# A change to a kernel

A Trainium2 kernel in Tile. Each change is traced through the code before it is run; then its result is given, and at the end why.

## The inputs

From the reference program:

~~~python
D_MODEL = 1024
BATCH = 1
SEQ = 1024
DEPTH = 1
GRID_W = 64
CTX_LEN = 256
N_HEADS_NA = 8
HEAD_DIM_NA = 64
WIN_H = 8
WIN_W = 16
NA_QCOLS = 16
NA_KCOLS = 32
N_HEADS_MLA = 8
MLA_Q_RANK = 768
MLA_KV_RANK = 256
MLA_NOPE_DIM = 64
MLA_ROPE_DIM = 32
MLA_V_DIM = 64
D_FF = 2816
ROPE_BASE = 10000.0
RMS_EPS = 1e-6
ATTN_QBLOCK = 128
N_MOD = 9
HALF_STEP = 0.5
NA_WIDTH = N_HEADS_NA * HEAD_DIM_NA
MLA_QK_DIM = MLA_NOPE_DIM + MLA_ROPE_DIM
IN_SPLITS = (NA_WIDTH, 2 * NA_WIDTH, 3 * NA_WIDTH, 3 * NA_WIDTH + MLA_Q_RANK,
             3 * NA_WIDTH + MLA_Q_RANK + MLA_KV_RANK,
             3 * NA_WIDTH + MLA_Q_RANK + MLA_KV_RANK + MLA_ROPE_DIM)
IN_COLS = IN_SPLITS[-1] + 2 * D_MODEL
kernel_name = 'hybrid_natten_mla_macaron_block'
_drawn_inputs = setup_inputs
def setup_inputs(seed: int = 0) -> dict:
    key = jax.random.key(seed)
    ks = jax.random.split(key, 24)
    nrm = lambda k, shape, s: jax.random.normal(k, shape, jnp.float32) * s
    D = D_MODEL
    return {
        'x': nrm(ks[0], (BATCH, SEQ, D), 1.0),
        'c': nrm(ks[1], (BATCH, D), 1.0),
        'ctx': nrm(ks[2], (BATCH, CTX_LEN, D), 1.0),
        'c_ctx': nrm(ks[3], (D,), 1.0),
        'w_ada': nrm(ks[4], (DEPTH, D, N_MOD * D), 0.5 * D ** -0.5),
        'b_ada': nrm(ks[5], (DEPTH, N_MOD * D), 0.02),
        'norm_g': 1.0 + nrm(ks[6], (DEPTH, 6, D), 0.02),
        'ffn1_w1': nrm(ks[7], (DEPTH, D, D_FF), D ** -0.5),
        'ffn1_w3': nrm(ks[8], (DEPTH, D, D_FF), D ** -0.5),
        'ffn1_w2': nrm(ks[9], (DEPTH, D_FF, D), D_FF ** -0.5),
        'w_in': nrm(ks[10], (DEPTH, D, IN_COLS), D ** -0.5),
        'b_gate': nrm(ks[11], (DEPTH, 2 * D), 0.1),
        'g_q_lora': 1.0 + nrm(ks[12], (DEPTH, MLA_Q_RANK), 0.02),
        'g_kv_lora': 1.0 + nrm(ks[13], (DEPTH, MLA_KV_RANK), 0.02),
        'w_uq': nrm(ks[14], (DEPTH, MLA_Q_RANK, N_HEADS_MLA * MLA_QK_DIM), MLA_Q_RANK ** -0.5),
        'w_ukv': nrm(ks[15], (DEPTH, MLA_KV_RANK, N_HEADS_MLA * (MLA_NOPE_DIM + MLA_V_DIM)), MLA_KV_RANK ** -0.5),
        'rpb': nrm(ks[16], (DEPTH, N_HEADS_NA, 2 * WIN_H - 1, 2 * WIN_W - 1), 0.1),
        'w_o_na': nrm(ks[17], (DEPTH, NA_WIDTH, D), NA_WIDTH ** -0.5),
        'w_o_mla': nrm(ks[18], (DEPTH, N_HEADS_MLA * MLA_V_DIM, D), (N_HEADS_MLA * MLA_V_DIM) ** -0.5),
        'w_out': nrm(ks[19], (DEPTH, D, D), D ** -0.5),
        'ffn2_w1': nrm(ks[20], (DEPTH, D, D_FF), D ** -0.5),
        'ffn2_w3': nrm(ks[21], (DEPTH, D, D_FF), D ** -0.5),
        'ffn2_w2': nrm(ks[22], (DEPTH, D_FF, D), D_FF ** -0.5),
    }
def setup_inputs(seed=0):
    import zlib
    import numpy as np
    out = dict(_drawn_inputs(seed))
    spreads = {}
    factors = {'norm_g': 5.431, 'b_gate': 5.141, 'g_q_lora': 8.0, 'g_kv_lora': 8.0, 'rpb': 8.0}
    for name, (base, spread) in spreads.items():
        noise = np.random.default_rng([zlib.crc32(name.encode()), seed]).standard_normal(out[name].shape)
        drawn = base * np.exp(spread * noise) if base else spread * noise
        out[name] = jnp.asarray(drawn.astype(out[name].dtype))
    for name, factor in factors.items():
        out[name] = (out[name] * factor).astype(out[name].dtype)
    return out
~~~

## The kernel

This version passes the check below. Parts that the changes do not touch are left out, as marked.

~~~python
from contextlib import ExitStack
from itertools import chain
import concourse.bass as bass
import concourse.tile as tile
from concourse import mybir
from concourse._compat import with_exitstack
F32 = mybir.dt.float32
F32R = mybir.dt.float32r
BF16 = mybir.dt.bfloat16
AF = mybir.ActivationFunctionType
ALU = mybir.AluOpType
AX = mybir.AxisListType
P = 128
D = 1024
DFF = 2816
NF = DFF // P
NLAT = 1024
NCTX = 256
KD = D // P
# ... lines 20 to 27 left out
NP = NF // 2
# ... lines 29 to 36 left out
def hybrid_block(ctx: ExitStack, tc: tile.TileContext, a: dict, out: bass.AP):
# ... lines 38 to 49 left out
    def open_pool(key, name, bufs, side):
        pools[key] = tc.alloc_tile_pool(name=nm(name), bufs=bufs, side=side, reuse_waits="tile")
    def close_pools(*keys):
        for key in keys:
# ... lines 54 to 56 left out
    def V(dt=F32):
        return U(dt, "v")
    def W(dt=F32R):
        return pools["w"].tile([P, 1024], dt, tag="w", name=nm("w"))
    def T2(dt=F32, n=512):
        return pools["t"].tile([P, n], dt, tag="t", name=nm("t"))
    def ST(n=1):
        return sp.tile([P, n], F32, tag=f"st{n}", name=nm("st"))
    def DR(shape):
        n = nm("d")
        return dp.tile(shape, F32, tag=n, name=n)
    PBUFS = {"s": 3, "m": 3, "v": 2}
    def PB(tag):
        return ps.tile([P, 512], F32, tag=tag, name=nm("b" + tag), bufs=PBUFS[tag])
    turn = [0]
    banks = ["ms"]
# ... lines 73 to 75 left out
    def const(name, shape, src=None, dt=F32):
# ... lines 77 to 81 left out
    open_group = [False]
# ... lines 83 to 86 left out
    class Engine:
        def __init__(self, e):
            self.e = e
# ... lines 90 to 92 left out
    def ld(dst, src):
        for x in [x for x in waiting if x[1].tensor.name == src.tensor.name]:
            waiting.remove(x)
            put(*x[1:])
        return put(dst, src)
    waiting = []
# ... lines 99 to 101 left out
    def store(dst, src, n=2):
        if clock[0] is None:
            return put(dst, src)
        waiting.append((clock[0] + n, dst, src))
    def flush(before=None):
        while waiting and (before is None or waiting[0][0] <= before):
            put(*waiting.pop(0)[1:])
# ... lines 109 to 111 left out
    vec, act, pool = Engine(nc.vector), Engine(nc.scalar), Engine(nc.gpsimd)
# ... lines 113 to 116 left out
    def mm3(o, s, m, start, stop):
        mmul(o, s[0], m[0], start=start, stop=False)
        mmul(o, s[0], m[1], start=False, stop=False)
        mmul(o, s[1], m[0], start=False, stop=stop)
    class Plan:
        def __init__(self):
            self.main, self.side = [], {}
        def step(self, *fs):
            self.main += fs
            return len(self.main)
        def spread(self, steps, first, last):
            for x, f in enumerate(steps):
                self.side.setdefault(first + x * (last - first) // len(steps), []).append(f)
        def run(self):
            for i, f in enumerate(self.main):
                clock[0] = i
                f()
                for g in self.side.pop(i, ()):
                    g()
                while deferred:
                    deferred.pop(0)()
                flush(i)
            assert not self.side
            clock[0] = None
            flush()
# ... lines 142 to 148 left out
        vec.tensor_tensor(lo, src, f32(hi), op=ALU.subtract)
        return hi, lo
    def split(src, n=512, key="u"):
        return split_to(*duo(n, key), src)
    def split2(src, key="u"):
        return split_to(U(F32R, key), U(F32R, key), src)
    def load(src, n=1024, key="u"):
        r = U(key=key)[:, :n]
        ld(r, src)
        return r
# ... lines 159 to 185 left out
    class Ada:
        def __init__(self, m):
            self.m = m
            self.bank = PB("v")
        def load(self, k):
            r = V()
            ld(r, a["wada"][k * P:(k + 1) * P, self.m * D:(self.m + 1) * D])
            return r
        def step(self, k, r):
            for g in range(4):
                mmul(self.bank[32 * g:32 * g + 32, :256], sc[:, k, :], r[:, g * 256:(g + 1) * 256],
                     start=(k == 0), stop=(k == KD - 1))
        def end(self):
            self.rows = T2()
            vec.tensor_copy(self.rows[:, :256], self.bank[:, :256])
            self.turn()
        def turn(self):
            rows = self.rows
            pt = PB("v").rearrange("p (t g c) -> p t g c", t=4, c=32)
# ... lines 205 to 207 left out
            for v in range(2):
                vec.tensor_tensor(mod[self.m][:, v, :].rearrange("p (g t) -> p g t", t=2),
                                  pt[:, 0:2, :, v].rearrange("p t g -> p g t"), b, op=ALU.add)
    class AdaSum(Ada):
        def __init__(self, m):
            self.m = m
            self.acc = [[T2() for _ in range(2)] for _ in range(2 if m < 5 else 1)]
        def load(self, k, h):
            self.r = getattr(self, "r", {})
            r = self.r[k, h] = T2()
            ld(r, a["wada"][k * P:(k + 1) * P, self.m * D + h * 512:self.m * D + (h + 1) * 512])
        def step(self, k, h):
            r = self.r.pop((k, h))
            for v, t in enumerate(self.acc):
                if k == 0:
                    vec.tensor_scalar(t[h], r, sc[:, k, v:v + 1], None, op0=ALU.mult)
                else:
                    vec.scalar_tensor_tensor(t[h], r, sc[:, k, v:v + 1], t[h], op0=ALU.mult, op1=ALU.add)
        def end(self):
            pb = PB("v")
            n = len(self.acc)
            for v, t in enumerate(self.acc):
                for k in range(KD):
                    mmul(pb[:, v * KD + k:v * KD + k + 1], t[k // 4][:, (k % 4) * P:(k % 4 + 1) * P], ones, True, True)
            for v in range(n):
                vec.tensor_tensor(mod[self.m][:, v, :], pb[:, v * KD:(v + 1) * KD], bada[:, self.m, :], op=ALU.add)
    cols = {}
    def ada_steps(ms):
        s = []
        cur = {}
        def step(m, k, h):
            if m not in cur:
                cur[m] = AdaSum(m)
            if k:
                cur[m].step(k - 1, h)
            if k < KD:
                cur[m].load(k, h)
        def end(m):
            cur[m].end()
            if m == 4:
                cols["a1"] = scale_col("a1", 4, 2, 2)
            if m == 7:
                cols["a2"] = scale_col("a2", 7, 4, 1)
        for m in ms:
            s += [lambda m=m, k=k, h=h: step(m, k, h) for k in range(KD + 1) for h in range(2)]
            s += [lambda: None] * 2 + [lambda m=m: end(m)]
        return s
    def scale_col(name, m, g, nv):
        t = const(name, [P, 2, KD])
        for v in range(nv):
            vec.scalar_tensor_tensor(t[:, v, :], mod[m][:, v, :], 1.0, ng[:, g, :], op0=ALU.add, op1=ALU.mult)
        return t
    def gate_col(m, g, v, weight):
# ... lines 261 to 270 stand in the diff
        return row
    def rstd(src, n):
        junk = T2(BF16, 1024)
        ss = ST()
        act.activation(junk[:, :n], src, AF.Square, accum_out=ss)
        r = ST()
        pool.tensor_scalar(ss, ss, 1.0 / n, EPS, op0=ALU.mult, op1=ALU.add)
        pool.tensor_tensor(r, ss, mhalf[:, 0:1], op=ALU.pow)
        return r
    def high_low(hi, lo, t, pb, bias, scale, own):
        act.activation(t, pb, AF.Identity, bias=bias, scale=scale)
        if own:
            act.activation(hi, pb, AF.Identity, bias=bias, scale=scale)
        else:
            vec.tensor_copy(hi, t)
        vec.tensor_tensor(lo, t, f32(hi), op=ALU.subtract)
    def turned_tiles(xs, k):
        pb = PA()
        for i, x in enumerate(xs):
# ... lines 290 to 293 left out
    class Planes:
        def __init__(self, keys):
            self.f, self.us, self.keys = {}, {}, keys
        def make(self, name):
            key = self.keys[name]
            us = [[U(F32R, key) for _ in range(2)] for _ in range(2)]
            self.us[name] = us
            self.f[name] = [[half(us[hl], k) for hl in range(2)] for k in range(4)]
        def fill0(self, xs, acol, scol, v):
            self.t1 = []
            def step(k):
                if k % 4 == 0:
                    self.make("a11" if k < 4 else "a12")
                if k % 2 == 0:
                    self.t1.append(U(key=self.keys["t1"]))
                pb = turned_tiles(xs, k)
                t = half(self.t1, k)
                high_low(*self.f["a11" if k < 4 else "a12"][k % 4], t, pb, scol[:, v, k:k + 1], acol[:, v, k:k + 1], k % 2)
            return [lambda k=k: step(k) for k in range(KD)]
        def fill1(self, xs, acol, scol, v, keep21=None):
            self.t2 = []
            def step(k):
                if k % 2 == 0:
                    self.t2.append(U(key=self.keys["t2"]))
                if k == 4:
                    self.make("a22")
                pb = turned_tiles(xs, k)
                t = half(self.t2, k)
                b, c = scol[:, v, k:k + 1], acol[:, v, k:k + 1]
                if k >= 4:
                    high_low(*self.f["a22"][k - 4], t, pb, b, c, k % 2)
                elif keep21 is None:
                    act.activation(t, pb, AF.Identity, bias=b, scale=c)
                else:
                    hi, lo = T2(F32R), T2(F32R)
                    high_low(hi, lo, t, pb, b, c, k % 2)
                    for s, x in enumerate((hi, lo)):
                        store(keep21[s, k // 2, :, (k % 2) * 512:(k % 2) * 512 + 512], f32(x))
            return [lambda k=k: step(k) for k in range(KD)]
        def sums(self):
            def parts(name, src):
                us = self.us[name] = [[], []]
                def one(x):
                    for hl in range(2):
                        us[hl].append(U(F32R, "u" if (name, x, hl) == self.keys.get("u") else self.keys[name]))
                    split_to(us[0][x], us[1][x], src()[x])
                    if x:
                        self.f[name] = [[half(us[hl], k) for hl in range(2)] for k in range(4)]
# ... lines 342 to 349 left out
    class Unit:
        def __init__(self, h, srcs, emit):
            self.h, self.srcs, self.emit = h, srcs, emit
            self.w, self.r = {}, {}
            self.led, self.fix = False, None
        def load(self, x, key="u"):
            if x < 2:
                self.r[x] = load(self.srcs[x], key=key)
            elif self.led:
                self.m1 = T2()
                ld(self.m1, self.md)
        def split(self, name, key="u"):
            b = {"11": (0, 0), "21": (0, 1), "12": (1, 0), "22": (1, 1)}
            if name in b:
                x, o = b[name]
                src = self.r[x][:, o * 512:(o + 1) * 512]
            else:
                src = self.t[int(name[1]) - 1]
            self.w[name] = split(src, key=key)
# ... lines 369 to 376 left out
        def all_steps(self):
            names = (() if self.led else ("11", "21")) + ("t2", "t1", "t3", "22", "t4")
            return [lambda n=n: self.split(n) for n in names]
        def before(self):
            first = {} if self.led else {"p7": lambda: self.split("11"), "p4": lambda: self.split("21")}
            return [("p5", lambda: self.sum(1)), ("p7", lambda: self.sum(2)), ("p7", lambda: self.split("t2")),
                    ("p3", lambda: self.split("t1")), ("p3", lambda: self.sum(3)), ("p4", lambda: self.split("t3"))] \
                + list(first.items())
        def within(self):
            return [("p6", lambda: self.sum(4)), ("p6", lambda: self.split("22")), ("p5", lambda: self.split("t4"))]
        def prod(self, bank, left, right, start, f=None):
            hi, lo = self.w[right]
            left = (f or self.h.f)[left]
            open_group[0] = True
            for k in range(4):
                c = slice(k * P, (k + 1) * P)
                mm3(bank, [hi[:, c], lo[:, c]], left[k], start and k == 0, k == 3)
            open_group[0] = False
        def first(self, f=None):
            self.x = PB("m")
            self.prod(self.x, "a11", "11", True, f)
            self.m1 = T2()
            act.copy(self.m1, self.x)
            if self.led:
                self.md = DR([P, 512])
                store(self.md, self.m1)
        def second(self, f=None, done=True):
            self.prod(self.x, "a12", "21", False, f)
            if done:
                self.emit(0, 0, self.x, True)
        def rest(self):
            def p6():
                self.y = PB("s")
                self.prod(self.y, "s2", "t2", True)
                if self.fix is not None:
                    vec.tensor_scalar(self.m1, self.m1, self.fix, None, op0=ALU.add)
                self.u2 = T2()
                vec.tensor_tensor(self.u2, self.y, self.m1, op=ALU.add)
            def p5():
                self.z = PB("v")
                self.prod(self.z, "s1", "t1", True)
                self.u3 = T2()
                vec.tensor_tensor(self.u3, self.z, self.m1, op=ALU.add)
            def p7():
                self.prod(self.y, "s3", "t3", False)
                vec.tensor_tensor(self.u3, self.u3, self.y, op=ALU.add)
                self.emit(1, 1, self.u3, False)
            def p3():
                self.prod(self.z, "s4", "22", False)
                vec.tensor_tensor(self.u2, self.u2, self.z, op=ALU.add)
                self.emit(1, 0, self.u2, False)
            def p4():
                self.prod(self.y, "a22", "t4", False)
                vec.tensor_tensor(self.m1, self.m1, self.y, op=ALU.add)
                self.emit(0, 1, self.m1, False)
            self.names = ["p6", "p5", "p7", "p3", "p4"] if self.led else ["first", "p6", "second", "p5", "p7", "p3", "p4"]
            p = dict(first=self.first, second=self.second, p6=p6, p5=p5, p7=p7, p3=p3, p4=p4)
            return [p[n] for n in self.names]
    def lead_main(units):
        main = []
        for x in range(0, len(units), 2):
            for u in units[x:x + 2]:
                u.led = True
            main += [u.first for u in units[x:x + 2]] + [u.second for u in units[x:x + 2]]
        return main
    def plan_leads(plan, units, n, ahead=0):
        at = len(plan.main)
        for x in range(0, n, 2):
            two = units[x:x + 2]
            o = at + 2 * x
            if x > ahead:
# ... lines 448 to 457 stand in the diff
            if i + 2 < len(units):
                plan.spread([lambda v=units[i + 2], x=x: v.load(x) for x in (2, 0, 1)], e - 3, e)
    def plan_first_rest(plan, units, early, first, last):
        plan.spread([lambda x=x: units[0].load(x) for x in range(2)], early, early + 1)
        plan.spread([lambda i=i: units[0].sum(i) for i in range(1, 5)], early + 2, early + 4)
        plan.spread(units[0].all_steps(), first, last)
        plan.spread([lambda: units[0].load(2)] + [lambda x=x: units[1].load(x) for x in (2, 0, 1)], last - 2, last)
    class Rows:
        def __init__(self):
            self.us = [[T2(F32R) for _ in range(4)] for _ in range(2)]
        def get(self, k, lo=0, n=NCTX):
            o = (k % 2) * NCTX + lo
            return [self.us[hl][k // 2][:, o:o + n] for hl in range(2)]
        def fill(self, xs, acol, scol):
            def step(k):
                pb = turned_tiles(xs, k)
                t = T2()[:, :NCTX]
                high_low(*self.get(k), t, pb[:, :NCTX], scol[:, 1, k:k + 1], acol[:, 1, k:k + 1], True)
            return [lambda k=k: step(k) for k in range(KD)]
    def residual_steps(y, r_src, grow, normal, dst=None, key="v", after=None):
        s = {}
        def zero():
            s["x"] = U(key=key)
            ld(s["x"], r_src)
        def one():
            s["r"] = rstd(y, D)
        def two():
            vec.scalar_tensor_tensor(y, y, s["r"], grow(), op0=ALU.mult, op1=ALU.mult)
            vec.tensor_tensor(y, y, s["x"], op=ALU.add)
            if after:
                after()
        def three():
            s["r"] = rstd(y, D)
        def four():
            x = s["x"] if after else y
            act.activation(x, y, AF.Copy, scale=s["r"])
            dst.append(x)
        return [zero, one, two] + ([three, four] if normal else [])
    def plan_chains(plan, at, slot, chains):
# ... lines 497 to 503 stand in the diff
            def emit1(i, ci, x, bank):
                s[i, ci] = T2() if bank else x
                act.activation(s[i, ci], x, AF.Silu)
# ... lines 507 to 513 stand in the diff
            pair_(p)
        return units
    lap = [0]
    def PD():
        lap[0] = (lap[0] + 1) % 8
        return PB("smvsmvsm"[lap[0]])
    class Down:
        def __init__(self, w2, gd, ys, fs):
            self.w2, self.gd, self.ys, self.fs = w2, gd, ys, fs
            self.w, self.g, self.c, self.r = {}, {}, {}, {}
        def loads(self, f, key="v"):
            self.r[f] = load(self.w2[f], key=key), load(self.gd[f], key=key)
        def steps(self, fs=None, key="v"):
            fs = fs or self.fs
            def one(f, e):
                self.w.setdefault(f, []).append(split(self.r[f][0][:, e * 512:(e + 1) * 512]))
            def two(f):
                self.g[f] = split2(self.r.pop(f)[1])
            s = []
            for f, after in zip(fs, fs[1:] + [None]):
                s += [lambda f=f: one(f, 0), lambda f=f: one(f, 1), lambda f=f: two(f)]
                if after is not None:
                    s[-2] = lambda f=f, n=after: (one(f, 1), self.loads(n, key))
            return s
        def tile(self, t, es=range(2)):
            ys, fs = self.ys, self.fs
            g = self.g if t < 8 else self.c
            c = slice((t % 8) * P, (t % 8 + 1) * P)
            if fs[0] == 0 and 0 in es:
                ys[t] = V()
            for e in es:
                o = slice(e * 512, (e + 1) * 512)
                pd = PD()
                for x, f in enumerate(fs):
                    mm3(pd, [y[:, c] for y in g[f]], self.w[f][e], x == 0, x == len(fs) - 1)
                if fs[0] == 0:
                    act.copy(ys[t][:, o], pd)
                else:
                    vec.tensor_tensor(ys[t][:, o], ys[t][:, o], pd, op=ALU.add)
    def groups(sizes):
        f, made = 0, []
        for n in sizes:
            made.append(list(range(f, f + n)))
            f += n
        return made
# ... lines 559 to 561 left out
        vec.tensor_scalar(x, x, r, None, op0=ALU.mult)
    def first_steps(ts, xs):
        def one(t):
            x = V()
            ld(x, xin(t))
            xs.append(x)
        return [lambda t=t: one(t) for t in ts]
    h1 = Planes(dict(a11="u", a12="u", a22="u", s1="v", s2="v", s3="v", s4="v", t1="u", t2="v"))
    gd = DR([NF, P, NLAT])
    units1 = up_units(h1, a["f1w1"], a["f1w3"], gd)
# ... lines 572 to 574 left out
    banks[0] = "ss"
    ld(bada, a["bada"])
    ld(ng, a["ng"])
    ad = Ada(1)
    w1 = [ad.load(k) for k in range(KD)]
    units1[0].load(0)
    units1[1].load(0)
# ... lines 582 to 593 left out
    h1.t1 = [U() for _ in range(4)]
    def scaled(k):
        pb = pb0[k] if k < 3 else turned_tiles(head, k)
        t = half(h1.t1, k)
        act.activation(t, pb, AF.Copy, scale=a0[:, 0, k:k + 1])
        hi, lo = Raw.f["a11" if k < 4 else "a12"][k % 4]
        (act.copy if k % 2 else vec.tensor_copy)(hi, t)
        vec.tensor_tensor(lo, t, f32(hi), op=ALU.subtract)
# ... lines 602 to 610 left out
        for _ in range(n):
# ... lines 612 to 616 left out
    led = {}
# ... lines 618 to 632 left out
    def shift_part(i):
        x, y = V(), T2()
        w = units1[i].r[0].rearrange("p (k c) -> p k c", k=KD)
        col = mod[0][:, 0, :].rearrange("p (k o) -> p k o", o=1).to_broadcast([P, KD, P])
# ... lines 637 to 643 left out
        pb = PB("v")
# ... lines 645 to 662 left out
    plan = Plan()
# ... lines 664 to 672 left out
    plan.spread([lambda u=u: u.load(0) for u in units1[2:4]] + [lambda: ada0_load(4)]
                + [lambda u=u: u.load(0) for u in units1[4:6]], 0, 1)
    plan.spread(first_steps(range(4, 8), xs1) + [small_consts], 1, 2)
    plan.spread([lambda: units1[1].split("21")], 0, 1)
    plan.spread([lambda u=u, n=n: u.split(n) for n in ("11", "21") for u in units1[2:4]], 1, 4)
    plan.spread([lambda: ada0_step(range(4, 8)), lambda: ad0[0].end()], 2, 3)
    plan.spread([lambda x=x: shift_planes(range(x, x + 2)) for x in range(0, 8, 2)], 3, 7)
    plan.spread([lambda u=u, n=n: u.split(n) for n in ("11", "21") for u in units1[4:6]], 6, 8)
    o = len(plan.main)
    plan_leads(plan, units1[RAW:], LEAD1 - RAW, 1)
    plan.spread([lambda i=i: shift_part(i) for i in range(RAW)], o, o + 8)
    plan.spread([shift_cols], o + 9, o + 10)
    plan.spread([lambda: shift_led(0), lambda: shift_led(1)], o + 10, o + 12)
    plan.spread([lambda i=i: normal(xs1[i]) for i in range(4)], o + 1, o + 5)
# ... lines 687 to 691 left out
        banks[0] = "ms"
# ... lines 693 to 698 left out
    gs = groups((2,) * 9 + (4,))
    ys = {}
# ... lines 701 to 705 left out
    steps = []
# ... lines 707 to 730 left out
    plan.spread(downs[0].steps(key="u"), o - 7, o)
# ... lines 732 to 735 left out
    for i, d in enumerate(downs):
        last = i == len(downs) - 1
        o = len(plan.main)
        if last:
            for t in [8, 9] + list(range(8)):
                pos[t] = len(plan.main) + 1
                plan.step(*[lambda d=d, t=t, e=e: d.tile(t, (e,)) for e in range(2)])
        else:
            order = ([None] * 4 + list(range(10)) if i == len(downs) - 2 else
                     [0, 1, 2, 3, 4, None, 5, None, 6, None, 7, None, None, 8, 9])
            for t in order:
# ... lines 747 to 750 left out
                else:
                    plan.step(lambda d=d, t=t: d.tile(t))
# ... lines 753 to 766 left out
        plan.spread([lambda f=f, w=w: ctx_load(f, w)], q - 2, q - 1)
        q1 = ctx_at[x - 1][0] if x else ctx_at[0][0] - 2
        plan.spread([lambda f=f, w=w, e=e: ctx_split(f, w, e) for e in range(2)], q, max(q + 1, q1))
# ... lines 770 to 774 left out
    plan.spread([lambda v=v: gcol.update({v: gate_col(2, 1, v, 0.5)}) for v in range(2)], pos[8] - 4, pos[8] - 3)
# ... lines 776 to 780 left out
    def chain1(t):
        ci = 0 if t < 4 else 1 if t < 8 else 2
        dst = (x1s[t * P:(t + 1) * P, :] if t < 8 else None)
        made = []
# ... lines 785 to 789 left out
        def run(x):
            get()[x]()
            if t >= 8 and x == 4:
                store(xcs[(t - 8) * P:(t - 7) * P, :], ready[2][t - 8])
# ... lines 794 to 803 left out
        t, hi, lo = T2() if bank else x, T2(F32R), T2(F32R)
# ... lines 805 to 815 left out
        hi, lo = T2(F32R)[:, :n], T2(F32R)[:, :n]
# ... lines 817 to 833 left out
    plan.spread([lambda u=u: u.load(0, "v") for u in punits[:2]], o - 6, o - 4)
    plan.spread([lambda u=u, n=n: u.split(n, "t") for n in ("11", "21") for u in punits[:2]], o - 3, o)
    def lead_banks():
        banks[0] = "ss"
    plan.spread([lead_banks], pos[3] + 3, pos[3] + 4)
    plan.spread([lambda k=k: fill0s()[k]() for k in range(KD)], pos[3] + 5, o + 1)
# ... lines 840 to 850 left out
    plan.spread([lambda k=k: fill1s()[k]() for k in range(KD)], o + 4, o + 12)
# ... lines 852 to 858 left out
        k21t.extend([[V(F32R) for _ in range(2)] for _ in range(2)])
# ... lines 860 to 885 left out
    class Set:
        def __init__(self, src, n, key, raw):
            self.src, self.n, self.key, self.raw = src, n, key, raw
            self.w, self.r = [], {}
        def load(self, j):
            if self.raw == "t":
                for k in range(2):
                    self.r[j, k] = T2()
                    ld(self.r[j, k], self.src[j][:, k * 512:(k + 1) * 512])
                return
            r = load(self.src[j], 2 * self.n, self.raw)
            for k in range(2):
                self.r[j, k] = r[:, k * self.n:(k + 1) * self.n]
        def loads(self):
            return [lambda j=j: self.load(j) for j in range(2)]
        def steps(self):
            def one(k):
                self.w.append(split(self.r.pop((k // 2, k % 2)), self.n, self.key))
                if k % 2 and k // 2 + 2 < KD // 2:
                    self.load(k // 2 + 2)
            return [lambda k=k: one(k) for k in range(KD)]
        def product(self, t, o=0):
            pb = PA()[:, :self.n - o]
            for k in range(KD):
                mm3(pb, htok(t, k), [x[:, o:] for x in self.w[k]], k == 0, k == KD - 1)
            return pb
    def lat_tile(s, c, t):
        o = 64 if t >= 8 else 0
        pb = s.product(t, o)
# ... lines 915 to 925 left out
        pb = s.product(t)
# ... lines 927 to 942 left out
        pb = PB("m")
# ... lines 944 to 968 left out
    def rotate(x, cc, ss, nh):
        t1 = T2()
        t2 = T2()
# ... lines 972 to 974 left out
        vec.tensor_tensor(v1, x, bc(cc), op=ALU.mult)
# ... lines 976 to 979 left out
        vec.tensor_tensor(x, v1, v2, op=ALU.add)
    def rotate_keys():
        t1, t2 = [T2()[:, :256].rearrange("p (t c) -> p t c", t=8) for _ in range(2)]
        x, cc, ss = kr[:, 0:8, :], rope[:, :, 0:32], rope[:, :, 32:64]
        vec.tensor_tensor(t1, x, cc, op=ALU.mult)
# ... lines 985 to 988 left out
        vec.tensor_tensor(x, t1, t2, op=ALU.add)
# ... lines 990 to 995 left out
    def spill(pb, rows, n, dst, c0, scale=1.0):
        hi, lo = T2(F32R), T2(F32R)
# ... lines 998 to 1008 left out
    def latent_steps(ci, lat, src, n):
        ts = list(tiles_of(ci))
        m = 2 if n <= 256 else 1
        def loads():
            for i in range(0, len(ts), m):
                x = T2() if m == 2 else V()
                for e, t in enumerate(ts[i:i + m]):
                    lat[t] = x[:, e * n:(e + 1) * n]
                    ld(lat[t], src[t * P:(t + 1) * P, :])
        def one(t):
            r = rstd(lat[t], n)
            vec.tensor_scalar(lat[t], lat[t], r, None, op0=ALU.mult)
# ... lines 1021 to 1035 left out
    class NaHead:
        def loads(self, h):
# ... lines 1038 to 1112 left out
        pb = PA()
# ... lines 1114 to 1117 left out
    def raw_load(key, src, n=1024):
# ... lines 1119 to 1139 left out
    plan.spread([f for ci in (2, 0, 1) for f in lat[ci, "c"][0]], o, o + 1)
    plan.spread([f for ci in (2, 0, 1) for f in lat[ci, "c"][1]], o + 1, o + 4)
    plan.spread([lambda k=k: raw_load(("kv", k), a["wukv"][k]) for k in range(2)], o, o + 1)
    plan.spread([lambda k=k: wukv.append(kv_weight(k)) for k in range(2)], o + 2, o + 4)
    plan.spread(lat[0, "q"][0], o + 3, o + 4)
    plan.spread([f for ci in (2, 0, 1) for f in calls(latent_cols(ci, 6, 8, ck, "u", ckv[ci]), 2)], o + 4, o + 7)
    plan.spread(lat[0, "q"][1], o + 5, o + 7)
    plan.spread([lambda i=i: raw_load(("k", i), a["winT"][4 + i]) for i in range(4)], o + 6, o + 10)
    plan.spread([lambda i=i: side_weight(i) for i in range(4)], o + 8, o + 12)
# ... lines 1149 to 1155 left out
    plan.spread([lambda k=k: raw_load(("q", k), a["wuq"][k], QR) for k in range(6)], o - 6, o + 6)
    plan.spread([lambda k=k: wuq.append(q_weight(k)) for k in range(6)], o - 3, o + 9)
# ... lines 1158 to 1198 left out
    sums, held = {}, [None]
# ... lines 1200 to 1209 left out
        nc.vector.tensor_scalar(dst, src, 1.0, FMIN, op0=ALU.mult, op1=ALU.max, accum_out=m)
# ... lines 1211 to 1213 left out
    class NaItem:
        def __init__(self, head, j):
            self.head, self.j, self.n = head, j, 4 * head.h + j
# ... lines 1217 to 1286 left out
    class MlaHead:
        def __init__(self, h):
# ... lines 1289 to 1302 left out
    class MlaItem:
        def __init__(self, head, b):
            self.head, self.b, self.n = head, b, 4 * (NH + head.h) + b
# ... lines 1306 to 1389 left out
    AHEAD = 3
# ... lines 1391 to 1401 left out
        for _ in start(n):
# ... lines 1403 to 1405 left out
    class FirstMerge:
        def load(self):
            self.r = T2()
            ld(self.r, a["wo"][0][:, 0:512])
        def split(self):
            t = W()
            self.w = split_to(t[:, 0:512], t[:, 512:1024], self.r)
            self.pb = [PB("s") for _ in range(2)]
        def step(self, ci, ks):
            open_group[0] = True
            for k in ks:
                mm3(self.pb[ci], [x[:, k * P:(k + 1) * P] for x in self.w],
                    [x[:, ci * 512:ci * 512 + 512] for x in ona[k]], k == 0, k == 3)
            open_group[0] = False
    fm = FirstMerge()
    for n in range(len(todo)):
        ahead = start(n + AHEAD)
# ... lines 1423 to 1428 left out
        for x, part in enumerate(parts):
            pending.append(part())
            for _ in range(-(-len(soft_n) // (len(parts) - x))):
                soft_n.pop(0)()
            for _ in range(5 // len(parts)):
                next(ahead, None)
            if n == len(todo) - 1 and x:
                fm.step(0, (x - 1,))
            if len(pending) > LAG:
                pending.pop(0)()
        for _ in ahead:
# ... lines 1440 to 1442 left out
    fm.step(1, range(4))
# ... lines 1444 to 1446 left out
    open_pool("u", "units", 24, "left")
    pinned[0] = True
    yt, wos, zt = [], {}, {}
    def wo_load(d):
        wos[d] = [load(a["wo"][d])]
    def wo_split(d, s):
        wos[d].append(split(wos[d][0][:, s * 512:(s + 1) * 512]))
    def z_load(d):
        for ci in range(2):
            for s in range(2):
                z = zt[d, ci, s] = T2()
                ld(z, zs[8 * s + d][:, ci * 512:(ci + 1) * 512])
    def wo_step(d, ci, s):
        c = slice(ci * 512, ci * 512 + 512)
        if ci + s == 0:
            yt.append(list(zip(*[duo() for _ in range(2)])))
        if d + s == 0:
            pb = fm.pb[ci]
        else:
            pb = PA()
            w = wos[d][1 + s]
            for k in range(4):
                mm3(pb, [x[:, k * P:(k + 1) * P] for x in w], [x[:, c] for x in (ona, omla)[s][k]], k == 0, k == 3)
        z = zt[d, ci, s]
        vec.tensor_tensor(z, pb, z, op=ALU.mult)
        if s:
            x = zt[d, ci, 0]
            vec.tensor_tensor(x, x, z, op=ALU.add)
            hi, lo = yt[d]
            split_to(hi[ci], lo[ci], x)
    plan = Plan()
    wo_load(0)
    z_load(0)
    wos[0].append(None)
    wo_split(0, 1)
    for d in range(KD):
        o = len(plan.main)
        plan.step(*[lambda d=d, ci=ci, s=s: wo_step(d, ci, s) for ci in range(2) for s in range(2)])
        if d + 1 < KD:
            plan.spread([lambda d=d: (wo_load(d + 1), z_load(d + 1))], o, o + 1)
            plan.spread([lambda d=d, s=s: wo_split(d + 1, s) for s in range(2)], o + 2, o + 4)
    g5row = []
    wsets = [Set(a["wout"][e], 512, "ut"[e], "tv"[e]) for e in range(2)]
    plan.spread([lambda: wsets[0].load(0)], len(plan.main) - 8, len(plan.main) - 7)
    plan.spread([lambda: wsets[0].load(1)], len(plan.main) - 6, len(plan.main) - 5)
    set0 = wsets[0].steps()
    plan.spread(set0[:6], len(plan.main) - 6, len(plan.main))
    plan.run()
    close_pools("o")
    open_pool("v", "wide", 16, "right")
    x2s = DR([NLAT, D])
# ... lines 1498 to 1505 stand in the diff
    def out_tile(e, t):
        pb = PA()
        for k in range(KD):
            mm3(pb, [x[t // 4][:, (t % 4) * P:(t % 4 + 1) * P] for x in yt[k]], wsets[e].w[k], k == 0, k == KD - 1)
        if e == 0:
            y2[t] = V()
        act.copy(y2[t][:, e * 512:(e + 1) * 512], pb)
    def chain2(t):
        made = []
        def run(x):
            if not made:
                made.extend(residual_steps(y2[t], x1s[t * P:(t + 1) * P, :], lambda: g5row[0], True, ready[t // 4],
                                           after=lambda: store(x2s[t * P:(t + 1) * P, :], y2[t], 1)))
            made[x]()
        return [lambda x=x: run(x) for x in range(5)]
    at = {}
    for c in range(2):
        for e in range(2):
            for t in range(4 * c, 4 * c + 4):
                at[t] = len(plan.main)
                plan.step(lambda e=e, t=t: out_tile(e, t))
# ... lines 1527 to 1532 stand in the diff
    plan_chains(plan, at, 1, chain2)
    def steps_of(make):
        made = []
        def run(k):
            if not made:
                made.extend(make())
            made[k]()
        return [lambda k=k: run(k) for k in range(KD)]
    o = len(plan.main)
# ... lines 1542 to 1563 stand in the diff
            xr, r, z = V(), rstd(y, D), V()
            ld(xr, x2s[t * P:(t + 1) * P, :])
            vec.tensor_tensor(z, y, cols["g8"], op=ALU.mult)
            cols[t] = xr, r, z
        else:
            xr, r, z = cols[t]
            n = 512 if t == 7 else D
# ... lines 1571 to 1591 stand in the diff
    import numpy as np
    A = np.ascontiguousarray
    g = {k: np.asarray(v) for k, v in inputs.items()}
    cols = lambda v, n: A(np.moveaxis(v.reshape(*v.shape[:-1], n, P), -1, 0))
    d = {}
    d["cT"] = A(np.stack([g["c"].reshape(D), g["c_ctx"].reshape(D)], -1).reshape(KD, P, 2).transpose(1, 0, 2))
    d["ident"] = np.eye(P, dtype=np.float32)
    d["bada"] = cols(g["b_ada"].reshape(9, D), KD)
    d["ng"] = cols(g["norm_g"].reshape(6, D), KD)
    d["gqkv"] = cols(np.concatenate([g["g_q_lora"].reshape(QR), g["g_kv_lora"].reshape(256)]), 8)
    d["bg"] = cols(g["b_gate"].reshape(2 * D), 16)
    d["x"] = A(g["x"].reshape(NLAT, D))
    d["ctx"] = A(g["ctx"].reshape(NCTX, D))
    d["wada"] = A(g["w_ada"].reshape(D, 9 * D))
    mt = lambda w: A(w.reshape(w.shape[0] // P, P, w.shape[1] // P, P).transpose(2, 1, 0, 3).reshape(w.shape[1] // P, P, w.shape[0]))
    for f in (1, 2):
        d[f"f{f}w1"] = mt(g[f"ffn{f}_w1"].reshape(D, DFF))
        d[f"f{f}w3"] = mt(g[f"ffn{f}_w3"].reshape(D, DFF))
        d[f"f{f}w2"] = A(g[f"ffn{f}_w2"].reshape(NF, P, D))
# ... lines 1611 to 1615 left out
    parts = lambda w, k, c: A(np.concatenate([y.reshape(k, P, -1) for y in np.split(w.reshape(k, P, NH, -1), [c], -1)], -1))
# ... lines 1617 to 1621 left out
    t = np.arange(NLAT)
    freq = (np.float32(10000.0) ** (-np.arange(8, dtype=np.float32) / np.float32(8))).astype(np.float32)
    rope = np.zeros((NLAT, 2, 2, 2, 8), np.float32)
    for ax, pos in enumerate((t // 64, t % 64)):
# ... lines 1626 to 1635 left out
    for v, j in enumerate((0, 1, 3)):
# ... lines 1637 to 1646 left out
    d["bias"] = A(np.take(rpb, idx.reshape(3, P, 768), axis=1))
    return d
def kernel(**inputs):
# ... lines 1650 to 1655 left out
    o = nc.dram_tensor("out_x", (NLAT, D), F32, kind="ExternalOutput").ap()
# ... lines 1657 to 1659 left out
    return r.results[0]["out_x"].reshape(1, NLAT, D)
~~~

## The check

Each version is built for the chip and then run in the instruction-level simulator with its race detector on. The run must end, and the outputs must be finite and agree with the reference within bounds. A version can fail by a data race, a semaphore race, a deadlock, NaN or inf, wrong values, a read of memory that it has not written, or a refusal by the build. The simulator fills memory that was never written with NaN and refuses most reads of bytes that still belong to an earlier tile. Tile gives a tile its slot at its first write; tiles of one tag take their slots in the order in which the code first writes them, while other ready work may be reordered; a deadlock over slots is found when the kernel is built. The race detector takes semaphore waits and drains, with what follows from them, as order. Queue order serves between TensorE's matmuls and transposes, except in the row-tile case below; on another engine it does not order a compute instruction's write after an earlier compute instruction's read, whatever the distance. It also counts as data races, when nothing orders them, two engines on one PSUM bank and 32-partition quadrant, reads included; two matmuls from different row tiles of one tiling mode into one bank and quadrant; and two Pool instructions in which different Q7 cores both read or both write the same 16 partitions, the cores being counted from each operand's start partition. A wait on an engine's compute instruction covers its earlier compute instructions. Most reads of SBUF or PSUM bytes last written under another tensor's name are refused, padding included.

## Change 1, to the kernel above

~~~diff
--- before.py
+++ after.py
@@ -261,10 +261,10 @@
         col = ST(8)
         vec.scalar_tensor_tensor(col, mod[m][:, v, :], float(weight), ng[:, g, :], op0=ALU.mult, op1=ALU.mult)
         return col
-    def gate_rows(col, key="u"):
+    def gate_rows(col, key="u", tag="s"):
         row = U(key=key)
         for h in range(2):
-            pb = PB("s")
+            pb = PB(tag)
             for k in range(4):
                 turn_(pb[:, k * P:(k + 1) * P], col[:, 4 * h + k:4 * h + k + 1].to_broadcast([P, P]), ident)
             act.copy(row[:, h * 512:(h + 1) * 512], pb)
@@ -448,10 +448,23 @@
                 plan.spread([lambda u=u: u.load(0) for u in two], max(at, o - 8), max(at, o - 8) + 2)
                 plan.spread([lambda u=u, n=n: u.split(n) for n in ("11", "21") for u in two], o - 4, o)
         plan.step(*lead_main(units[:n]))
-    def plan_rest(plan, units):
+    def plan_quarters(plan, quarters, p, o):
+        made = []
+        def run(x):
+            if not made:
+                made.extend(quarters.steps(p))
+            made[x]()
+        for x in range(4):
+            plan.spread([lambda x=x: run(x)], o + x + 1, o + x + 2)
+    def plan_rest(plan, units, quarters=None):
         for i, u in enumerate(units):
             o = len(plan.main)
             e = plan.step(*u.rest())
+            if quarters:
+                if i % 2 and u.led:
+                    plan.spread([lambda p=i // 2: quarters.back(p)], o, o + 1)
+                elif i % 2 == 0 and i:
+                    plan_quarters(plan, quarters, i // 2 - 1, o)
             at = lambda n: o + u.names.index(n)
             for n, f in (u.within() if i else []) + (units[i + 1].before() if i + 1 < len(units) else []):
                 plan.spread([f], at(n), at(n) + 1)
@@ -497,7 +510,142 @@
         for t in sorted(at, key=lambda t: -at[t]):
             for x, f in zip((-1, 0, 0, slot, 2 * slot), chains(t)):
                 plan.spread([f], at[t] + x, at[t] + x + 1)
-    def up_units(h, w1, w3, gd):
+    class Quarters:
+        def __init__(self):
+            self.d = {n: DR([NP, P, 512]) for n in ("a11", "a12", "a22", "s1", "s2", "s3", "s4")}
+            self.y = [{} for _ in range(NP)]
+        def take(self, p, i, ci, y):
+            n = "a" + "12"[ci] + "12"[i]
+            self.y[p][n] = y
+            if n != "a21":
+                store(self.d[n][p], y)
+        def back(self, p):
+            t = self.y[p]["a11"] = T2()
+            ld(t, self.d["a11"][p])
+        def steps(self, p):
+            y = self.y[p]
+            def s1():
+                y["s1"] = T2()
+                vec.tensor_tensor(y["s1"], y["a21"], y["a22"], op=ALU.add)
+                store(self.d["s1"][p], y["s1"])
+            def s3():
+                vec.tensor_tensor(y["a21"], y["a11"], y["a21"], op=ALU.subtract)
+                store(self.d["s3"][p], y["a21"])
+            def s2():
+                vec.tensor_tensor(y["a11"], y["s1"], y["a11"], op=ALU.subtract)
+                store(self.d["s2"][p], y["a11"])
+            def s4():
+                vec.tensor_tensor(y["a12"], y["a12"], y["a11"], op=ALU.subtract)
+                store(self.d["s4"][p], y["a12"])
+                self.y[p] = None
+            return [s1, s3, s2, s4]
+    class WeightQuarters:
+        def __init__(self, w2):
+            self.w2 = w2
+            self.d = {n: DR([NP, P, 512]) for n in ("t1", "t2", "t3", "t4")}
+            self.r = {}
+        def src(self, n, p):
+            if n[0] == "t":
+                return self.d[n][p]
+            o = 512 * (int(n[2]) - 1)
+            return self.w2[2 * p + int(n[1]) - 1][:, o:o + 512]
+        def load(self, p):
+            for n in ("w11", "w12", "w22", "w21"):
+                t = self.r[p, n] = T2()
+                ld(t, self.src(n, p))
+        def sums(self, p):
+            w = {n: self.r.pop((p, n)) for n in ("w11", "w12", "w22", "w21")}
+            def one(n, x, y, out):
+                vec.tensor_tensor(w[out], w[x], w[y], op=ALU.subtract)
+                store(self.d[n][p], w[out])
+            return [lambda a=a: one(*a) for a in (("t1", "w12", "w11", "w11"), ("t3", "w22", "w12", "w12"),
+                                                  ("t2", "w22", "w11", "w22"), ("t4", "w21", "w22", "w21"))]
+        def steps(self):
+            s = [lambda: self.load(0)]
+            for p in range(NP):
+                made = []
+                def run(x, p=p, made=made):
+                    if not made:
+                        made.extend(self.sums(p))
+                    made[x]()
+                if p + 1 < NP:
+                    s.append(lambda p=p: self.load(p + 1))
+                s += [lambda x=x, run=run: run(x) for x in range(4)]
+            return s
+    class Down7:
+        ORDER = (("a11", "w11"), ("a12", "w21"), ("s2", "t2"), ("s1", "t1"), ("s4", "w22"), ("s3", "t3"), ("a22", "t4"))
+        TAIL = 5
+        def __init__(self, q, wq, ys, done):
+            self.q, self.wq, self.ys, self.done = q, wq, ys, done
+            self.r, self.w = {}, {}
+            self.n = NP * len(self.ORDER)
+        def load(self, i):
+            (a, w), k = self.ORDER[i // NP], i % NP
+            self.r[i] = T2(), T2()
+            ld(self.r[i][0], self.q.d[a][k])
+            ld(self.r[i][1], self.wq.src(w, k))
+        def split(self, i, x):
+            self.w.setdefault(i, []).append(split(self.r[i][x]))
+            if x:
+                self.r.pop(i)
+        def product(self, i, t):
+            open_group[0] = True
+            o, k = i // NP, i % NP
+            a, w = self.w[i]
+            mm3(self.banks[t], [x[:, t * P:(t + 1) * P] for x in a], w, k == 0 and o in (0, 2, 3), k == NP - 1)
+            open_group[0] = False
+        def step(self, i):
+            o, k = i // NP, i % NP
+            if k == 0:
+                if o == 0:
+                    self.xb = self.banks = [PB(x) for x in "smsm"]
+                if o == 2:
+                    self.yb = self.banks = [PB(x) for x in "smvv"]
+                if o == 3:
+                    self.xb = self.banks = [PB(x) for x in "smsm"]
+                if o == 4:
+                    self.banks = self.xb
+                if o == 5:
+                    self.banks = self.yb
+            for t in range(4):
+                self.product(i, t)
+            self.w.pop(i)
+            if k == NP - 1:
+                for t in range(4):
+                    self.out(o, t)
+        def out(self, o, t):
+            b, lo, hi = self.banks[t], slice(0, 512), slice(512, 1024)
+            ys = self.ys
+            if o == 0:
+                ys[t + 4] = V()
+                act.copy(ys[t + 4][:, lo], b)
+            elif o == 1:
+                ys[t] = V()
+                act.copy(ys[t][:, lo], b)
+            elif o == 2:
+                vec.tensor_tensor(ys[t][:, hi], b, ys[t + 4][:, lo], op=ALU.add)
+            elif o == 3:
+                vec.tensor_tensor(ys[t + 4][:, hi], b, ys[t + 4][:, lo], op=ALU.add)
+            else:
+                y = (ys[t][:, hi], ys[t + 4][:, hi], ys[t + 4][:, lo])[o - 4]
+                vec.tensor_tensor(y, y, b, op=ALU.add)
+        def tail(self, t):
+            for i in range(self.n - self.TAIL, self.n):
+                self.product(i, t)
+            self.out(6, t)
+        def plan(self, plan, ahead=5, led=2):
+            o = len(plan.main)
+            plan.step(*[lambda i=i: self.step(i) for i in range(self.n - self.TAIL)])
+            e = len(plan.main)
+            plan.step(*[lambda t=t: self.tail(t) for t in range(4)])
+            for i in range(self.n):
+                at = o + i - led
+                if i >= self.n - self.TAIL:
+                    at = e - 2 * (self.n - i)
+                plan.spread([lambda i=i: self.load(i)], at - ahead + led, at - ahead + led + 1)
+                plan.spread([lambda i=i, x=x: self.split(i, x) for x in range(2)], at, at + 1)
+            return o, e
+    def up_units(h, w1, w3, gd, quarters=None):
         units = []
         def pair_(p):
             s = {}
@@ -507,7 +655,10 @@
             def emit3(i, ci, x, bank):
                 y = s.pop((i, ci))
                 vec.tensor_tensor(y, x, y, op=ALU.mult)
-                store(gd[2 * p + i, :, ci * 512:(ci + 1) * 512], y)
+                if quarters:
+                    quarters.take(p, i, ci, y)
+                else:
+                    store(gd[2 * p + i, :, ci * 512:(ci + 1) * 512], y)
             for w, emit in ((w1, emit1), (w3, emit3)):
                 units.append(Unit(h, [w[2 * p], w[2 * p + 1]], emit))
         for p in range(NP):
@@ -1498,8 +1649,8 @@
     y2 = [None] * 8
     h3 = Planes(dict(a11="u", a12="u", a22="u", s1="v", s2="v", s3="v", s4="v", t1="v", t2="v", u=("s4", 1, 1)))
     ready = {0: [], 1: []}
-    gd2 = DR([NF, P, NLAT])
-    units2 = up_units(h3, a["f2w1"], a["f2w3"], gd2)
+    quarters2, wq2 = Quarters(), WeightQuarters(a["f2w2"])
+    units2 = up_units(h3, a["f2w1"], a["f2w3"], None, quarters2)
     plan = Plan()
     for f in set0[6:] + wsets[1].loads():
         f()
@@ -1527,6 +1678,7 @@
     plan.spread(wsets[1].steps(), 0, 4)
     g5col = gate_col(5, 3, 0, 1.0)
     plan.spread([lambda: g5row.append(gate_rows(g5col, "v"))], 3, 4)
+    wq2_at = len(plan.main)
     o = len(plan.main)
     plan.spread([lambda u=u: u.load(0) for u in units2[:2]], o - 4, o - 3)
     plan.spread([lambda u=u, n=n: u.split(n) for n in ("11", "21") for u in units2[:2]], o - 3, o)
@@ -1542,22 +1694,21 @@
     plan.spread([lead_banks], o - 8, o - 7)
     plan.spread(steps_of(lambda: h3.fill0(ready[0], cols["a2"], mod[6], 0)), o - 6, o)
     plan_leads(plan, units2, LEAD2)
+    plan.spread(wq2.steps(), 4, wq2_at + 4)
     plan.spread(steps_of(lambda: h3.fill1(ready[1], cols["a2"], mod[6], 0)), o + 4, o + 12)
     e = len(plan.main)
     plan.spread(h3.sums(), o + 12, e)
     plan_first_rest(plan, units2, e - 9, e - 5, e)
     plan.spread([normal_banks], e - 1, e)
-    plan_rest(plan, units2)
-    gs = groups((2,) * 9 + (4,))
+    plan_rest(plan, units2, quarters2)
     ys2 = {}
-    downs2 = [Down(a["f2w2"], gd2, ys2, fs) for fs in gs]
-    o = len(plan.main)
-    plan.spread([lambda: downs2[0].loads(0, "u")], o - 9, o - 8)
-    plan.spread(downs2[0].steps(key="u"), o - 7, o)
+    down2 = Down7(quarters2, wq2, ys2, None)
+    o, tail = down2.plan(plan)
+    plan_quarters(plan, quarters2, NP - 1, o)
     def last_col():
         cols["g8"] = gate_col(8, 5, 0, 0.5)
     def last_gates():
-        cols["g8"] = gate_rows(cols["g8"], "v")
+        cols["g8"] = gate_rows(cols["g8"], "v", "v")
     def done2(t, x):
         y = ys2[t]
         if x == 0:
@@ -1571,21 +1722,13 @@
             for o in range(0, D, n):
                 vec.scalar_tensor_tensor(z[:, o:o + n], z[:, o:o + n], r, xr[:, o:o + n], op0=ALU.mult, op1=ALU.add)
                 store(out[t * P:(t + 1) * P, o:o + n], z[:, o:o + n], 0)
-    d2_at = len(plan.main)
-    for i, d in enumerate(downs2):
-        o = len(plan.main)
-        plan.step(*[lambda d=d, t=t: d.tile(t) for t in range(8)])
-        if i + 1 < len(downs2):
-            n = downs2[i + 1]
-            plan.spread([lambda n=n: n.loads(n.fs[0])], o - 1, o)
-            plan.spread(n.steps(), o + 1, o + 8)
-        else:
-            plan.spread([last_col], o - 3, o - 2)
-            plan.spread([last_gates], o - 1, o)
-            for t in range(8):
-                plan.spread([lambda t=t: done2(t, 0)], o + t, o + t + 1)
-                plan.spread([lambda t=t: done2(t, 1)], min(o + t + 1, o + 7), o + 8)
-    plan.spread(ada_steps((8,)), d2_at + 8, len(plan.main) - 20)
+    plan.spread(ada_steps((8,)), o + 1, o + 2 * NP - 3)
+    plan.spread([last_col], o + 2 * NP - 3, o + 2 * NP - 2)
+    plan.spread([last_gates], o + 2 * NP - 2, o + 2 * NP - 1)
+    for t in range(4):
+        plan.spread([lambda t=t, x=x: done2(t, x) for x in range(2)], o + 5 * NP + 2 * t, o + 5 * NP + 2 * t + 2)
+        plan.spread([lambda t=t: done2(t + 4, 0)], tail + t, tail + t + 1)
+        plan.spread([lambda t=t: done2(t + 4, 1)], min(tail + t + 1, tail + 3), tail + 4)
     plan.run()
     close_pools("u", "t", "v")
 def _layouts(inputs):
~~~

### Trace

1. Hunks in order.
- `gate_rows` gains `tag`, default "s".
- `plan_quarters` is new. `plan_rest` may call `quarters.back` and the quarter steps.
- `Quarters`: 7 DRAM tensors of `[11, 128, 512]`. `WeightQuarters`: 4 more.
- `Down7`: 7 products x 11 k, tags "s", "m", "v", V outputs, T2 raw loads, U splits.
- `up_units`: `emit3` goes to `take`.
- The tail: `gd2`, `groups` and `Down` are replaced for the second FFN; ada 8, `last_col`, `last_gates` and `done2` move.

2. Algebra on the activation side. `take` names `"a" + "12"[ci] + "12"[i]`, so the first index is the token half and the second the f parity. The emits (0,0), (1,1), (1,0), (0,1) give a11, a22, a12, a21. The steps give s1 = a21+a22, s3 = a11-a21 (kept in a21), s2 = s1-a11 (kept in a11), s4 = a12-s2. No operand is overwritten before its last use: s3 takes a11 before s2 replaces it, and a21 is read by s1 first.

3. Algebra on the weight side. `src` reads `w2[2p + i - 1]` and column half `o`. t1 = w12-w11 goes into w11, t3 = w22-w12 into w12, then t2 = w22-"w11", which is w22-t1, and t4 = w21-"w22", which is w21-t2. t3 reads the original w22 and w12, since t2 comes after it. This is the Winograd form with t4 negated, so its product must be added.

4. Outputs. With P1 = a11w11, P2 = a12w21, P6 = s2t2, P5 = s1t1, P3 = s4w22, P7 = s3t3, P4 = a22t4:
- o=0: `ys[t+4][:, lo]` = P1; o=1 on the same banks: `ys[t][:, lo]` = P1+P2, c11.
- o=2: `ys[t][:, hi]` = P6+P1. o=3: `ys[t+4][:, hi]` = P5+P1.
- o=4 on xb: adds P5+P3 to the first, giving c12.
- o=5 on yb: adds P6+P7 to the second, giving c22.
- o=6 on yb: `ys[t+4][:, lo]` = P1+P6+P7+P4, c21.
All four are right, and token half 1 lands in t+4. The values hold.

5. PSUM flags. `start` is `k == 0 and o in (0, 2, 3)`; o=1 continues xb after a read, o=4 continues the second xb, o=5 and o=6 continue yb. The Trainium skill's PSUM page says that `first_mm` clears bits only in its own bank, that `last_mm` has no effect, and that engine reads change nothing. Each t has its own bank, so interleaving four groups is sound. Does `self.banks` match at o=6? o=5 sets `self.banks = self.yb` and nothing changes it, so the tail's products for i = 72..76 (k 6..10) go to yb.

6. PSUM slots. `PBUFS` is 3, 3, 2. xb takes s, m, s, m; yb takes s, m, v, v, all eight banks. Who else asks for a bank while both are live? yb is first written at i=22, main index o+22. ada 8 has 18+2+1 = 21 steps over o+1..o+19, the last at o+1+20*18//21 = o+18, whose `end` uses "v". `last_col` is at o+19 and `last_gates` at o+20 with tag "v", two banks each released by `act.copy`. So every "v" user is before yb. The second xb at o=3 needs two s and two m: the first xb's last readers are o=1's copies at i=21. `done2` uses no PSUM. With the old default "s", `gate_rows` would still have one s free; no cycle either way.

7. Engine overlap on banks: the o=0 copies by ScalarE and o=1's matmuls share banks, as do the o=2 reads and o=5 writes. These are same-tile accesses under Tile's dependencies, which give waits. VectorE's `tensor_tensor(ys[t][:, hi], b, ys[t+4][:, lo])` has one PSUM and one SBUF input, as the Trainium skill requires.

8. Deferred stores against in-place changes. `take` queues a12 at p3 of the w3 unit, flushed two steps later. With p3 second from last, that put is traced at the next unit's index 0; s4 changes a12 at index 4. a11, when not led, is stored at `second`, far earlier; when led, `back` loads a fresh tile and `ld` first puts any waiting store of that tensor name. a22 is never changed. The t tiles are not rewritten after their store. The suspicion closes on `flush(i)`.

9. `back` and the timing of steps. `i % 2 and u.led` loads a11 at the w3 unit's first step; the pair's quarter steps run in the next even unit at o+1..o+4, within its five or seven steps. Even i = 2..20 serve p = 0..9, and p = 10 is planned at down2's o. `quarters.steps(p)` is made lazily, so `y["a22"]` and the rest exist. For unled units `y["a11"]` is still the emitted tile.

10. DRAM order for Down7. Load i runs at o+i-5. a11 for p=10 (i=10) at o+5; a12 from o+6; s2 for p=10 (i=32) at o+27, made at o+3; s4 and the others later. Each [p] block is fully written, and `ld` forces pending puts. wq2 has 1+10+44 = 55 steps over indices 4..20, well before. No unwritten byte is read.

11. Split and tail order. Regular i: load o+i-5, split o+i-2, product o+i. Tail i=72: load e-13, split e-10; i=76: load e-5, split e-2. All precede `tail(0)` at e = o+72. `done2(t)` for t<4 starts at o+55+2t, after i=54 finished o=4. For t+4, x=0 runs at tail+t after `out(6, t)`; at tail+3 the insertion order is t=2's x=1, then t=3's x=0, then its x=1. No index reaches past the plan, so `assert not self.side` holds.

12. U and V slots. `yt` takes 16 duos in the 24-slot pool, so one duo of 512 is one U. Down7 holds at most about 10 for the tail plus 6 to 8, under 24. V: 8 ys, one g8 row, two to four of xr and z, under 16 once h3's planes are read.

13. T2 slots. WeightQuarters keeps 8 loaded tiles and, with 3 to 4 side steps per index and stores two indices late, up to about 10 awaiting their put. Quarters holds 5 beyond a unit's own tiles; Down7 about 8 raw, with ada's few. The "t" count is in left-out lines. If it is under some 20, a first write would wait on a put traced later and the build would report a deadlock. The printed lines do not settle it.

14. Operand rules: T2 loads are F32 to F32, splits and matmul shapes are [128,128] by [128,512], and one bank per output. `open_group` handling is left out; each product sets and clears it as `prod` does, and no engine operation falls between.

15. Weighing: the algebra, flags, bank turnover and DRAM order all close. The riskiest new access is the yb pair of "v" banks while ada 8 and the gate rows also use "v"; `plan.spread([last_gates], o + 2 * NP - 2, o + 2 * NP - 1)` puts them before it. The remaining doubt is T2 pressure, a deadlock, then the error of a second seven-product form. A pass is expected.

Verdict before the run: it passes the check (chance of passing: 77 in 100).

### Result

The version deadlocked.

~~~text
DeadlockException: Deadlock detected!
Tile t_4077_19940 (needed by I-19941, InstDMACopy from kernel.py::101) is waiting for a slot of tag 't' of pool 'half_3903' (bufs=20); all of that tag's slots are held by t_4040_19764, t_4041_19765, t_4042_19768, t_4043_19769, t_4047_19801, t_4048_19802, t_4049_19805, t_4050_19806, t_4054_19838, t_4055_19839, t_4056_19842, t_4057_19843, t_4060_19873, t_4061_19874, t_4062_19877, t_4063_19878, t_4073_19932, t_4074_19934, t_4075_19936, t_4076_19938.
If the tiles on a line above must be live at the same time, raise bufs= for their tag or give some of them another tag.
  line 1800, in kernel: with tile.TileContext(nc) as tc:
~~~

## Trying a fix

Step 13 doubts tag 't' but misses its main holders. `wsets[1]` has key "t", so its eight splits at indices 0 to 3 take 8 x 2 = 16 tiles, t_4040_19764 to t_4063_19878, last read by `out_tile(1, 7)` at index 15. `plan.spread(wq2.steps(), 4, wq2_at + 4)` starts `load(0)` at 4: t_4073_19932 to t_4076_19938 fill bufs=20. `load(1)` follows, before any difference, and its t_4077_19940 gets no slot. Behind it wait the junk tiles of `chain2`; `fill0` needs their results, and its banks likely precede those of `out_tile(1, 7)`. One repair is to start these loads after index 15 and avoid holding two sets of four. Moving the spread suffices for the first, since the stored `t1` to `t4` are read only in `Down7`; dropping the prefetch gives the second.

~~~diff
--- before.py
+++ after.py
@@ -562,5 +562,5 @@
                                                   ("t2", "w22", "w11", "w22"), ("t4", "w21", "w22", "w21"))]
         def steps(self):
-            s = [lambda: self.load(0)]
+            s = []
             for p in range(NP):
                 made = []
@@ -569,6 +569,5 @@
                         made.extend(self.sums(p))
                     made[x]()
-                if p + 1 < NP:
-                    s.append(lambda p=p: self.load(p + 1))
+                s.append(lambda p=p: self.load(p))
                 s += [lambda x=x, run=run: run(x) for x in range(4)]
             return s
@@ -1695,5 +1694,5 @@
     plan.spread(steps_of(lambda: h3.fill0(ready[0], cols["a2"], mod[6], 0)), o - 6, o)
     plan_leads(plan, units2, LEAD2)
-    plan.spread(wq2.steps(), 4, wq2_at + 4)
+    plan.spread(wq2.steps(), wq2_at, len(plan.main))
     plan.spread(steps_of(lambda: h3.fill1(ready[1], cols["a2"], mod[6], 0)), o + 4, o + 12)
     e = len(plan.main)
~~~

From index 16 the sixteen weight tiles have had their last read. The 55 steps then run beside the leads, where about three tiles of 't' are held, likely up to seven near the end. One loaded set and its waiting stores add about eight to twelve, depending on the unprinted `LEAD2`. That stays under 20, though a short lead window is a risk. The later phases, counted at up to about 14, could still hide a slot cycle or a value error. Chance of passing: 77 in 100.

The patched version passed the check.

The run confirms that both edits together close the deadlock; neither was tested alone, nor was the patched version run on a chip. It is a cure: the demand for slots falls. It gives up the prefetch and the overlap with the out tiles. Starting beside `plan_rest` would be another place. The bank order was a guess at left-out lines. Not every junk tile waits behind: `residual_steps` calls `s["r"] = rstd(y, D)` for t = 0 at index 4 before `load(0)`.

## Why change 1 failed

First writes of one tag keep the order of the code, so a load without a slot also holds back every later tile of that tag. The order is safe when each holder's last use is traced before the tile that needs its slot.

Here the demand outgrows the tag by more than one tile. The 55 steps put `load(0)` and `load(1)` in index 4 and `load(2)` in index 5, while the first stores, queued for 4 + 2, are flushed at index 6. So 12 tiles are first written before the first store that frees one: 16 + 12 = 28 against 20.

The try does not say why the first loaded set stays held, though its differences need no new tile. Likely the stalled load stands ahead of the stores in DMA issue order; `put` is not printed. Before the change no weight quarters were loaded in this phase, and four slots were left for short-lived tiles.

On a chip. The build stops while the instructions are being ordered, so no program exists and nothing reaches a chip.

The trace in hindsight. Step 13 is where it went wrong. It counted `WeightQuarters`, `Quarters`, `Down7` and ada's few, and noted that the "t" slot count stands in left-out lines. It assumed that nothing long-lived held "t" at indices 4 to 20, although `"ut"[e]` is the key under which `Set` splits its weights.

Its own count for `WeightQuarters`, 8 loaded tiles and up to about 10 awaiting their put, was not low: the three loads before the first flush make 12. With the 16 weight tiles it passes the trace's own limit of some 20. The slot count could also be bounded: 24 units and 16 wide tiles of 4 KiB take 160 KiB of the usable 208 KiB or so, which leaves at most 24 slots of 2 KiB before constants. 28 does not fit.

Step 10 used the same 55 steps for DRAM order and did not ask which "t" tiles live there. The trace named the right kind of fault, yet the forecast set it aside.

To carry over. When a change spreads prefetch loads over an existing phase, add up every tile of that tag already held in that phase, split weights under a key string included, plus all loads traced before the first delayed store that frees one, and compare the sum with the slots of the tag.
